# A change to a kernel

A Trainium2 kernel in Tile. Each change is traced through the code before it is run; then its result is given, and at the end why.

## The inputs

From the reference program:

~~~python
D_MODEL = 1024
BATCH = 1
SEQ = 1024
DEPTH = 2
DEC_BATCH = 8
DEC_SEQ = 4
PAST_LEN = 8192
PAGE_SIZE = 128
D_INNER = 2 * D_MODEL
LRU_BLOCK = 128
LRU_HEADS = D_INNER // LRU_BLOCK
LRU_CONV_W = 4
LRU_C = 8.0
CCM_CONV_W = 31
N_LRU = (DEPTH + 1) // 2
N_CCM = DEPTH // 2
RMS_EPS = 1e-6
LN_EPS = 1e-5
kernel_name = 'hawk_conformer_hybrid_step'
_first_inputs = setup_inputs
_narrow_inputs = setup_inputs
~~~

The reference program's inputs, by name, type and shape:

~~~text
x_prompt: float32 [1, 1024, 1024]
x_sample: float32 [8, 4, 1024]
state_lru_conv: float32 [1, 8, 3, 2048]
state_lru_h: float32 [1, 8, 2048]
state_ccm_conv: float32 [1, 8, 30, 2048]
norm_g: float32 [2, 1024]
final_norm_g: float32 [1024]
lru_w_in: float32 [1, 1024, 4096]
lru_conv_w: float32 [1, 4, 2048]
lru_conv_b: float32 [1, 2048]
lru_w_a: float32 [1, 16, 128, 128]
lru_b_a: float32 [1, 2048]
lru_w_i: float32 [1, 16, 128, 128]
lru_b_i: float32 [1, 2048]
lru_lam: float32 [1, 2048]
lru_w_out: float32 [1, 2048, 1024]
ccm_w_in: float32 [1, 1024, 6144]
ccm_b_in: float32 [1, 6144]
ccm_dw_w: float32 [1, 31, 2048]
ccm_dw_b: float32 [1, 2048]
ccm_ln_g: float32 [1, 2048]
ccm_ln_b: float32 [1, 2048]
ccm_w_out: float32 [1, 2048, 1024]
ccm_b_out: float32 [1, 1024]
~~~

## The kernel

This version passes the check below. Parts that the changes do not touch are left out, as marked.

~~~python
import numpy as np
import concourse.bacc as bacc
import concourse.bass as bass
import concourse.tile as tile
from concourse import mybir
from concourse.bass_utils import run_bass_kernel_spmd
F = mybir.dt.float32
FR = mybir.dt.float32r
AF = mybir.ActivationFunctionType
OP = mybir.AluOpType
AX = mybir.AxisListType
D = 1024
DI = 2048
NP = 1024
NB, NS = 8, 4
NT = NP + NB * NS
C = 352
NCH = NT // C
KD, KI = D // 128, DI // 128
W0, W1 = 4, 31
SLOT = 1088
NSLOT = 42
NQUICK = 2
NSMALL = 9
NPRE = 30
PRE0 = 8
MM = 9
PER = 29.0
NSH = 4
NSPILL = 12
GRP = (3, 2, 1, 0)
SQD = ()
TLS = True
M0 = (0,5,8,9,9)
SHL = 10.0
PRED = 2
GLU = 3.0
SUB = (0, 128, 224)
RMS_EPS, LN_EPS = 1e-6, 1e-5
_W = [("norm_g", 2 * KD), ("final_g", KD), ("conv_w", KI * W0), ("conv_b", KI), ("b_a", KI), ("b_i", KI),
      ("lam", KI), ("b_in", 3 * KI), ("dw_b", KI), ("ln_g", KI), ("ln_b", KI), ("b_out", KD)]
_S = [("h0", KI * NB), ("hist0", KI * NB * (W0 - 1))]
_L = [("dw_w", KI * W1)]
def _offsets(parts):
    off, n = {}, 0
    for name, w in parts:
        off[name] = n
        n += w
    return off, n
OFF, PAR = _offsets(_W)
OFF_S, PAR_S = _offsets(_S)
def build(tc, xT, par_d, ps_d, pl_d, win0, wg, wout0, win1, wout1, hist1, hist1n,
# ... lines 53 to 57 left out
    with ctx:
        cp = ctx.enter_context(tc.tile_pool(name="consts", bufs=1))
        gp = ctx.enter_context(tc.tile_pool(name="small", bufs=NSMALL))
        qp = ctx.enter_context(tc.tile_pool(name="quick", bufs=NQUICK))
        sl = ctx.enter_context(tc.tile_pool(name="slots", bufs=NSLOT))
        pp = ctx.enter_context(tc.tile_pool(name="psum", bufs=4, space=bass.MemoryType.PSUM))
        px = {}
        def psum_pool(name, bufs):
            if "ctx" in px:
                px.pop("ctx").close()
            px["ctx"] = ExitStack()
            px["pool"] = px["ctx"].enter_context(tc.tile_pool(
                name=name, bufs=bufs, space=bass.MemoryType.PSUM, reuse_waits="tile"))
        psum_pool("aux", 4)
        dr = ctx.enter_context(tc.tile_pool(name="scratch", bufs=1, space=bass.MemoryType.DRAM))
        def slot(dt=F, name="s", n=SLOT):
            return sl.tile([128, SLOT], dt, tag="s", name=name)[:, :n]
        def quick(name, n=SLOT):
            return qp.tile([128, SLOT], F, tag="q", name=name)[:, :n]
        def small(dt=F, name="g", n=C):
            return gp.tile([128, C], dt, tag="g", name=name)[:, :n]
        def bank(name="mm"):
            return pp.tile([128, 512], F, tag="mm", name=name)
        def aux(name):
            return px["pool"].tile([128, 512], F, tag="aux", name=name)
        def bank2(name):
            return px["pool"].tile([128, 1024], F, tag="cv", name=name)
        def cs(c):
            return slice(c * C, c * C + C)
        ev = []
        def at(t, fn, *a):
            ev.append((t, len(ev), fn, a))
        def flush():
            for _, _, fn, a in sorted(ev, key=lambda e: e[:2]):
                fn(*a)
            ev.clear()
        par = cp.tile([128, PAR], F, name="par")
        ident = cp.tile([128, 128], F, name="ident")
        ones = cp.tile([128, 1], F, name="ones")
        avg = cp.tile([128, 128], F, name="avg")
        c8 = cp.tile([128, 2, KI], F, name="c8")
        st_conv = cp.tile([128, KI, (NB + 1) * (W0 - 1)], F, name="st_conv")
        st_h = cp.tile([128, KI, NB + 1], F, name="st_h")
        sm = cp.tile([128, 64], F, name="sm")
        x1d = dr.tile([KD, 128, NT], F, name="x1d")
        zd = dr.tile([KI, 128, NT], F, name="zd")
        od = dr.tile([KI, 128, NT], F, name="od")
        ones_r = cp.tile([1, 128], FR, name="ones_r")
        nss = cp.tile([128, NB * NS], F, name="nss")
        wld = dr.tile([NPRE, 128, D], F, name="wld")
        lay = {}
        def P(name, i, n=1):
            if name in OFF_S:
                return lay[0][:, OFF_S[name] + i:OFF_S[name] + i + n]
            if name == "dw_w":
                return lay[1][:, i:i + n]
            return par[:, OFF[name] + i:OFF[name] + i + n]
        seq = []
        B = {}
# ... lines 117 to 119 left out
        def w_load(n):
            while state["load"] <= n and state["load"] < len(seq):
                i = state["load"]
                raws[i] = slot(name=f"wraw{i}_", n=1024)
                sp.dma_start(raws[i], seq[i])
                if i in early:
                    lows[i] = slot(name=f"wlow{i}_", n=1024)
                    sp.dma_start(lows[i], wld[early[i]])
                state["load"] += 1
        def w_conv(n, split=False):
            while state["conv"] <= n and state["conv"] < len(seq):
                i = state["conv"]
# ... lines 132 to 142 left out
        def w_use(n, ahead=1):
            w_conv(n + ahead)
            w_load(n + ahead + 1)
            return hls[n]
        def mm(ps, terms):
            n = len(terms)
            for i, (wh, wl, ah, al) in enumerate(terms):
                pe.matmul(ps, wh, ah, start=(i == 0), stop=False)
                pe.matmul(ps, wh, al, start=False, stop=False)
                pe.matmul(ps, wl, ah, start=False, stop=(i == n - 1))
        def in_terms(w, hn, c):
            h, l = w
            return [(h[:, k * 128:k * 128 + 128], l[:, k * 128:k * 128 + 128],
                     hn[k][0][:, cs(c)], hn[k][1][:, cs(c)]) for k in range(KD)]
        def rstd(accs, dim, eps, i):
            st = aux("st")
            for s, o in enumerate(SUB):
                for q, a in enumerate(accs):
                    pe.matmul(st[:, s:s + 1], a[:, o:o + 128], ones, start=(q == 0), stop=(q == len(accs) - 1))
            v, y, u = (sm[:, 12 * i + 3 * q:12 * i + 3 * q + 3] for q in range(3))
            dve.tensor_scalar(v, st[:, 0:3], 1.0 / dim, eps, op0=OP.mult, op1=OP.add)
            return newton(v, y, u)
        def newton(v, y, u):
            act.activation(u, v, AF.Sqrt)
            dve.reciprocal(y, u)
            dve.tensor_mul(u, y, y)
            dve.tensor_mul(u, u, v)
            dve.tensor_scalar(u, u, -0.5, 1.5, op0=OP.mult, op1=OP.add)
            dve.tensor_mul(y, y, u)
            return y
        def bcast(y, out):
            for s, o in enumerate(SUB):
                pe.transpose(out[:, o:o + 128], y[:, s:s + 1].to_broadcast([128, 128]), ident)
        def sumsq(a, xs, first, add):
            if first:
                act.activation(a, xs, AF.Square)
            else:
                q = small(name="sq")
                act.activation(q, xs, AF.Square)
                add.tensor_add(a, a, q)
        x1 = []
        hn0, hn1 = [], []
        seq += [win0[0], win0[KI], win0[1], win0[KI + 1]]
        for s in range(2, KI - 1):
            seq += [win0[s], win0[KI + s]]
            if s == 3:
                seq += [wout0[0, 0], wout0[0, 1]]
            elif 4 <= s < KI - 2:
                seq.append(wout0[s // 2 - 1, s % 2])
        seq += [win0[KI - 1], wout0[6, 0], win0[2 * KI - 1], wout0[6, 1], wout0[7, 0], wout0[7, 1]]
        n0 = len(seq)
        order = []
        order += [(q, j) for j in range(5) for q in "gv"]
        zn = 0
        for j in range(5, KI):
            order += [("g", j), ("v", j)]
            if (j - 5) % 4 != 3:
                order.append(("z", zn))
                zn += 1
        order += [("z", j) for j in range(zn, KI)]
        order = [(q, (j + 4 * GRP[0]) % KI if q == "z" else j) for q, j in order]
        seq += [win1[{"g": KI, "v": 0, "z": 2 * KI}[q] + j] for q, j in order]
        for g in range(4):
            seq += [wout1[GRP[g], o] for o in range(4)]
        early.update((n0 + PRE0 + q, q) for q in range(NPRE))
        def pre_load(i):
            r = B["pre", i] = quick("pre", 1024)
            sp.dma_start(r, seq[i])
        def pre_low(i):
            r = B.pop(("pre", i))
            h = slot(FR, "preh", 1024)
            act.activation(h, r, AF.Copy)
            (dve if early[i] % PRED == PRED - 1 else pool).tensor_sub(r, r, h.bitcast(F))
            sp.dma_start(wld[early[i]], r)
        x1.extend(slot(name=f"x1_{k}", n=NT) for k in range(KD))
        pool.dma_start(par, par_d)
        for c in range(NCH):
            for k in range(KD):
                sp.dma_start(x1[k][:, cs(c)], xT[k][:, cs(c)])
            if c < 2:
                w_load(2 * c + 1)
            if c == 0:
                lay[0] = cp.tile([128, KI * W1 + KI], F, tag="lay", name="lay0")
        pool.dma_start(lay[0][:, :PAR_S], ps_d)
        pool.memset(ones, 1.0)
        pool.memset(avg, 1.0 / DI)
        act.activation(ones_r, avg[0:1, :], AF.Copy, scale=float(DI))
        pool.memset(ident, 0.0)
        pool.affine_select(ident, ident, pattern=[[-1, 128]], compare_op=OP.not_equal, fill=1.0,
                           base=0, channel_multiplier=1)
        hn0.extend((slot(FR, "hh", NT), slot(FR, "hl", NT)) for _ in range(KD))
        def rms_sum(c, i, add, k=None):
            if i < 2:
                B["acc", c, i] = small(name="acc")
            sumsq(B["acc", c, i % 2], x1[i if k is None else k][:, cs(c)], i < 2, add)
        def rms_stat(c):
            y = rstd([B.pop(("acc", c, 0)), B.pop(("acc", c, 1))], D, RMS_EPS, c)
            B["pb", c] = aux("pb")
            bcast(y, B["pb", c])
        def hn_mul(c, k, g0):
            t_ = B["hn", c, k] = small(name="hn")
            dve.scalar_tensor_tensor(t_, x1[k][:, cs(c)], P("norm_g", g0 + k), B["pb", c][:, :C],
                                     op0=OP.mult, op1=OP.mult)
        def hn_high(hn, c, k):
            act.activation(hn[k][0][:, cs(c)], B["hn", c, k], AF.Copy)
        def hn_low(hn, c, k, eng):
            eng.tensor_sub(hn[k][1][:, cs(c)], B.pop(("hn", c, k)), hn[k][0][:, cs(c)].bitcast(F))
        def ev_hn(t_, hn, c, g0, step):
            for k in range(KD):
                at(t_ + step * k, hn_mul, c, k, g0)
                at(t_ + step * k + 0.5, hn_high, hn, c, k)
                at(t_ + step * k + 2 * step + 0.1, hn_low, hn, c, k, dve if k % 2 else pool)
        for c, b in enumerate((3.0, 13.0, 23.0)):
            for k in range(KD):
                at(b + 0.45 * k, rms_sum, c, k, dve)
            at(b + 5.0, rms_stat, c)
            if c == 0:
                at(b + 5.1, w_conv, 0, True)
                at(b + 9.0, w_conv, 1, True)
            ev_hn(b + 7.2, hn0, c, 0, 0.6)
        def softplus():
            lam = P("lam", 0, KI)
            lt = small(name="lt")
            L_ = [lt[:, q * KI:q * KI + KI] for q in range(8)]
            act.activation(L_[0], lam, AF.Abs)
            act.activation(L_[1], L_[0], AF.Sigmoid, scale=-1.0)
            dve.tensor_scalar(L_[2], L_[1], -1.0, 2.0, op0=OP.mult, op1=OP.add)
            dve.reciprocal(L_[3], L_[2])
            dve.tensor_mul(L_[4], L_[1], L_[3])
            dve.tensor_mul(L_[5], L_[4], L_[4])
            dve.tensor_scalar(L_[6], L_[5], 2.0 / 17, 2.0 / 15, op0=OP.mult, op1=OP.add)
            for q in range(6, -1, -1):
                dve.tensor_mul(L_[6], L_[6], L_[5])
                dve.tensor_scalar(L_[6], L_[6], 2.0 / (2 * q + 1), None, op0=OP.add)
            dve.tensor_mul(L_[6], L_[6], L_[4])
            dve.tensor_scalar(L_[7], lam, -1.0, 0.0, op0=OP.mult, op1=OP.max)
            dve.tensor_add(L_[6], L_[6], L_[7])
            dve.tensor_scalar(c8[:, 0], L_[6], 8.0, None, op0=OP.mult)
            dve.tensor_scalar(c8[:, 1], L_[6], -8.0, None, op0=OP.mult)
        def sv(ap, n):
            return ap.rearrange("p (b t) -> p b t", t=n)
        def xb_unit(s, wi, c):
            w_ = w_use(wi)
            if c == 0:
                B["pad", s] = slot(name=f"pad{s}", n=NP + 3 + NB * 7)
                pad = B["pad", s]
                pool.memset(pad[:, 0:3], 0.0)
                pool.tensor_copy(sv(pad[:, NP + 3:], 7)[:, :, 0:3], sv(P("hist0", s * NB * 3, NB * 3), 3))
            ps = bank(f"xp{s}_{c}_")
            mm(ps[:, :C], in_terms(w_, hn0, c))
            B["ps", "x", s, c] = ps
        def xb_evac(s, c):
            pad, ps = B["pad", s], B.pop(("ps", "x", s, c))
            if c < NCH - 1:
                act.activation(pad[:, 3 + c * C:3 + c * C + C], ps[:, :C], AF.Copy)
            else:
                n = NP - c * C
                act.activation(pad[:, 3 + c * C:3 + NP], ps[:, :n], AF.Copy)
                act.activation(sv(pad[:, NP + 3:], 7)[:, :, 3:7], sv(ps[:, n:C], NS), AF.Copy)
        def conv0(s, k):
# ... lines 303 to 320 left out
            del B["pad", s], B["acc", s]
        def split(key, src, lo):
            h, l = slot(FR, f"{key[0]}h{key[1]}", NT), slot(FR, f"{key[0]}l{key[1]}", NT)
            act.activation(h, src, AF.Copy)
            lo.tensor_sub(l, src, h.bitcast(F))
            B[key] = (h, l)
        def xc_split(s):
            split(("xcs", s), B["xc", s], dve)
        def gate_w(s):
            r = small(name="graw", n=256)
            sp.dma_start(r, wg[s])
            h = small(FR, "gwh", 256)
            l = small(FR, "gwl", 256)
            act.activation(h, r, AF.Copy)
            pool.tensor_sub(l, r, h.bitcast(F))
            B["gw", s] = (h, l)
        def z_unit(s, wi, c):
            ps = bank(f"zp{s}_{c}_")
            mm(ps[:, :C], in_terms(w_use(wi), hn0, c))
            B["ps", "z", s, c] = ps
        def z_evac(s, c):
            ps = B.pop(("ps", "z", s, c))
            if c == 0:
                B["zs", s] = slot(name=f"zs{s}", n=NT)
            act.activation(B["zs", s][:, cs(c)], ps[:, :C], AF.Silu)
        def gate_unit(s, u):
            g, c = divmod(u, NCH)
            h, l = B["gw", s]
            xh, xl = B["xcs", s]
            ps = aux(f"gp{s}_{u}_")[:, :C]
            mm(ps, [(h[:, g * 128:g * 128 + 128], l[:, g * 128:g * 128 + 128], xh[:, cs(c)], xl[:, cs(c)])])
            if c == 0:
                B["ri"[g], s] = slot(name=f"{'ri'[g]}{s}", n=NT)
            act.activation(B["ri"[g], s][:, cs(c)], ps, AF.Sigmoid, bias=P("b_a" if g == 0 else "b_i", s))
            if u == 2 * NCH - 1:
                del B["gw", s], B["xcs", s]
        def chain(s, q):
            r, i = B["r", s], B["i", s]
            smp = slice(NP, NT, NS)
# ... lines 360 to 396 left out
            else:
                if s < KI - 1:
                    split(("gs", s), B["zs", s], pool)
                del B["zs", s], B["r", s], B["i", s]
        def out_unit(ws, k, c):
            ps = bank(f"op{ws[0][0]}_{k}_{c}_")
            terms = []
            for p, wi in ws:
                h, l = hls[wi]
                for kk in range(2):
                    o = kk * 512 + k % 4 * 128
                    gh, gl = B["gs", 2 * p + kk]
                    terms.append((h[:, o:o + 128], l[:, o:o + 128], gh[:, cs(c)], gl[:, cs(c)]))
            mm(ps[:, :C], terms)
            B["ps", "o", k, c] = ps
        def out_evac(k, c):
            ps = B.pop(("ps", "o", k, c))
            dve.tensor_add(x1[k][:, cs(c)], ps[:, :C], x1[k][:, cs(c)])
        UNIT = 3.585
        t = 16.5
        wi = 0
        def ev_in(f, g, s, c):
            nonlocal t
            at(t, f, s, wi, c)
            t += UNIT
            at(t, g, s, c)
        def ev_conv(s):
            for k in range(W0):
                at(t + 0.3 + 1.25 * k, conv0, s, k)
            at(t + 5.4, xc_split, s)
            at(t + 6, gate_w, s)
        def ev_xb(s):
            nonlocal wi
            for c in range(NCH):
                ev_in(xb_unit, xb_evac, s, c)
            wi += 1
            ev_conv(s)
        def ev_z(s):
            nonlocal wi
            for c in range(NCH):
                ev_in(z_unit, z_evac, s, c)
            wi += 1
        def ev_out(p, hf):
            nonlocal t, wi
            at(t, w_use, wi)
            for ob in range(4):
                for c in range(NCH):
                    at(t, out_unit, [(p, wi)], hf * 4 + ob, c)
                    t += UNIT / 4
                    at(t, out_evac, hf * 4 + ob, c)
            wi += 1
        def ev_gate(s):
            nonlocal t
            for u in range(2 * NCH):
                at(t, gate_unit, s, u)
                t += 0.45
            ds_ = (0.5, 1.6, 4.8, 6.6, 7.2, 8.4, 9.8) if s < KI - 1 else (0.5, 1.6, 4.8, 6.6, 7.2, 10.9, 11.0)
            for q, d in enumerate(ds_):
                at(t + d, chain, s, q)
        for c in range(NCH):
            if c < NCH - 1:
                for n, (f, g) in enumerate(((xb_unit, xb_evac), (z_unit, z_evac)) * 2):
                    wi = n
                    ev_in(f, g, n // 2, c)
            else:
                for n, f, g in ((0, xb_unit, xb_evac), (2, xb_unit, xb_evac), (1, z_unit, z_evac),
                                (3, z_unit, z_evac)):
                    wi = n
                    ev_in(f, g, n // 2, c)
                    if n % 2 == 0:
                        ev_conv(n // 2)
        at(t, softplus)
        wi = 4
        ev_xb(2)
        ev_gate(0)
        ev_z(2)
        ev_gate(1)
        ev_xb(3)
        ev_gate(2)
        ev_z(3)
        ev_out(0, 0)
        ev_out(0, 1)
        ev_gate(3)
        for s in range(4, KI - 1):
            ev_xb(s)
            ev_z(s)
            if s < KI - 2:
                ev_out(s // 2 - 1, s % 2)
            ev_gate(s)
        for q in range(NPRE):
            tq = 130.0 + (t - 130.0) * q / NPRE
            at(tq, pre_load, n0 + PRE0 + q)
            at(tq + 6.0, pre_low, n0 + PRE0 + q)
        ev_xb(KI - 1)
        ev_out(6, 0)
        ev_gate(KI - 1)
        ev_z(KI - 1)
        for q in range(3):
            at(t - 9 + 3 * q, w_conv, wi + q)
        t += 2.0
        def new_hn1():
            hn1.extend((slot(FR, "hh", NT), slot(FR, "hl", NT)) for _ in range(KD))
        def spill_x1(k):
            sp.dma_start(x1d[k], x1[k])
        for c in range(NCH):
            for i in range(KD):
                k = (i + 4) % KD
                at(t, out_unit, [(6, wi), (7, wi + 2)] if k >= 4 else [(7, wi + 1)], k, c)
                t += UNIT / 2 if k >= 4 else UNIT / 4
                at(t, out_evac, k, c)
                at(t + 0.4, rms_sum, c, i, dve if i % 2 else pool, k)
            at(t + 1.5, rms_stat, c)
            if c == 0:
                at(t + 3, new_hn1)
            ev_hn(t + 4, hn1, c, KD, 0.75)
        for k in range(KD):
            at(t + 12, spill_x1, k)
        wi += 3
        assert wi == n0
        def l1_unit(q, j, wi, c):
            ps = bank(f"{q}p{j}_{c}_")
            mm(ps[:, :C], in_terms(w_use(wi), hn1, c))
            B["ps", q, j, c] = ps
        def l1_evac(q, j, c):
            ps = B.pop(("ps", q, j, c))
            if c == 0 and (q, j) not in B:
                B[q, j] = slot(name=f"{q}{j}", n=NT)
            o = B[q, j][:, cs(c)]
# ... lines 525 to 532 left out
        def glu(j):
            v, g = B.pop(("v", j)), B.pop(("g", j))
            cpad = B["c", j] = slot(name=f"cpad{j}", n=NP + W1 - 1)
            spad = B["s", j] = small(name=f"spad{j}", n=272)
            s3 = sv(spad, W1 - 1 + NS)
            sp.dma_start(s3[:, :, 0:W1 - 1], sv(hist1[j], W1 - 1))
            dve.memset(cpad[:, 0:W1 - 1], 0.0)
            dve.tensor_mul(s3[:, :, W1 - 1:], sv(v[:, NP:], NS), sv(g[:, NP:], NS))
            dve.tensor_mul(cpad[:, W1 - 1:], v[:, :NP], g[:, :NP])
            act.dma_start(o_cp[j], cpad[:, NP:])
            act.dma_start(o_cs[j].rearrange("p (b t) -> p b t", t=NS), s3[:, :, W1 - 1:])
        M = list(M0) + [MM] * (KI - len(M0))
        def dw(j, k, n=1):
            return P("dw_w", j * W1 + k, n)
        def prod(j, k):
            p = slot(name=f"part{j}_", n=NP) if k == 0 else quick(f"prod{j}_{k}", NP)
            act.activation(p, B["c", j][:, k:k + NP], AF.Identity, scale=dw(j, k),
                           bias=P("dw_b", j) if k == 0 else 0.0)
            if k == 0:
                B["part", j] = p
            else:
                pool.tensor_add(B["part", j], B["part", j], p)
        def tap(j, k):
            x = B["c", j][:, k:k + NP]
            if k == M[j]:
                B["cps", j] = bank2(f"cv{j}_")
                if j < 2:
                    for h in (0, 512):
                        pe.matmul(B["cps", j][:, h:h + 512], ones_r, hn1[0][0][0:1, h:h + 512], start=True, stop=True)
                if k == 0:
                    dve.tensor_scalar(B["cps", j], x, dw(j, k), P("dw_b", j), op0=OP.mult, op1=OP.add)
                    return
                y = B.pop(("part", j))
            else:
                y = B["cps", j]
            if k == W1 - 1:
                B["o", j] = slot(name=f"co{j}", n=NT)
                o = B["o", j][:, :NP]
            else:
                o = B["cps", j]
            dve.scalar_tensor_tensor(o, x, dw(j, k), y, op0=OP.mult, op1=OP.add)
            if k == W1 - 1:
                del B["cps", j], B["c", j]
        def smp_mul(j):
            t_ = B["st", j] = slot(name=f"smp{j}", n=NB * NS * W1)
            s_, w = B.pop(("s", j)), dw(j, 0, W1)
            win = bass.AP(tensor=s_.tensor, offset=s_.offset, ap=[s_.ap[0], [W1 - 1 + NS, NB], [1, NS], [1, W1]])
            wb = bass.AP(tensor=w.tensor, offset=w.offset, ap=[w.ap[0], [0, NB], [0, NS], [1, W1]])
            pool.tensor_mul(t_.rearrange("p (b t w) -> p b t w", b=NB, t=NS), win, wb)
        def smp_red(j):
            o = B["o", j][:, NP:]
            dve.tensor_reduce(o, B.pop(("st", j)).rearrange("p (n w) -> p n w", w=W1), axis=AX.X, op=OP.add)
            if j < NSH:
                dve.tensor_scalar(o, o, P("dw_b", j), None, op0=OP.add)
            else:
                dve.scalar_tensor_tensor(o, o, P("dw_b", j), nss, op0=OP.add, op1=OP.add)
        def csum(j):
            if j == 1:
                B["sum"] = slot(name="sum", n=NT)
                pool.tensor_add(B["sum"], B["o", 0], B["o", 1])
            elif j:
                pool.tensor_add(B["sum"], B["sum"], B["o", j])
        def shift_make():
            r = B["nsr"] = slot(FR, "nsr", NT)
            for c in range(NCH):
                ps = bank(f"sh{c}_")
                pe.matmul(ps[0:1, :C], avg[:, 0:1], B["sum"][:, cs(c)], start=True, stop=True)
                act.activation(r[0:1, cs(c)], ps[0:1, :C], AF.Copy, scale=-float(KI // NSH))
        def shift_wide():
            n = B["nsb"] = slot(name="nsb", n=NT)
            for c in range(NCH):
                ps = bank(f"sw{c}_")
                pe.matmul(ps[:, :C], ones_r, B["nsr"][0:1, cs(c)], start=True, stop=True)
                act.activation(n[:, cs(c)], ps[:, :C], AF.Copy)
            pool.tensor_copy(nss, n[:, NP:])
            dve.scalar_tensor_tensor(B["sum"], n, float(NSH), B["sum"], op0=OP.mult, op1=OP.add)
        def shift_sub(j):
            dve.tensor_add(B["o", j], B["o", j], B["nsb"])
            if j == NSH - 1:
                del B["nsb"]
        def shift_mm(j):
            for h in (0, 512):
                pe.matmul(B["cps", j][:, h:h + 512], ones_r, B["nsr"][0:1, h:h + 512], start=False, stop=True,
                          skip_group_check=True)
            if j == KI - 1:
                del B["nsr"]
        def square(j):
            if j == 0:
                q = B["ssq"] = slot(name="ssq", n=NT)
            else:
                q = quick("sq", NT)
            act.activation(q, B["o", j], AF.Square)
            if j == KI - 1:
                B["sq"] = q
            elif j:
                (dve if j in SQD else pool).tensor_add(B["ssq"], B["ssq"], q)
            if j < NSPILL:
                sp.dma_start(od[j], B.pop(("o", j)))
        t1 = t
        ready = {}
        def l1_begin():
            lay[1] = cp.tile([128, KI * W1 + KI], F, tag="lay", name="lay1")
            sp.dma_start(lay[1][:, :KI * W1], pl_d)
            sp.dma_start(o_lconv, st_conv.rearrange("p a b -> p (a b)"))
            sp.dma_start(o_lh, st_h.rearrange("p a b -> p (a b)"))
        at(t1 + 4, l1_begin)
        at(t1 + 20, psum_pool, "conv", 2)
        at(t1 + 200, lambda: sp.dma_start(o_ch, hist1n))
        for c in range(NCH):
            for n, (q, j) in enumerate(order[:2]):
                at(t, l1_unit, q, j, wi + n, c)
                t += UNIT
                at(t, l1_evac, q, j, c)
        ready[0] = t
        wi += 2
        for q, j in order[2:]:
            for c in range(NCH):
                at(t, l1_unit, q, j, wi, c)
                t += UNIT
                at(t, l1_evac, q, j, c)
            wi += 1
            if q == "v":
                ready[j] = t
        t_in = t
        S = t1 + 24.0
        t_s = S + PER * (NSH + 1) + 3.5 + SHL
        at(t_s, shift_make)
        at(t_s + 3.5, shift_wide)
        for j in range(KI):
            gl = ready[j] + (GLU if j > 3 else 0.6)
            st = max(S + PER * j, gl + 1.4)
            lead = min(PER, st - gl - 1.4)
            at(gl, glu, j)
            for k in range(M[j]):
                at(st - lead + (lead - 2.0) * k / M[j], prod, j, k)
            at(st + 1.0, smp_mul, j)
            n = W1 - M[j]
            for k in range(M[j], W1):
                f = 2.0 * (k - M[j]) / n
                at(st + PER * (f if j < KI - 1 or f < 1 else 1 + (f - 1) * 0.55), tap, j, k)
            end = st + PER * (2 if j < KI - 1 else 1.55)
            at(end - 0.01, smp_red, j)
            if j < KI - 1:
                at(end + 0.5, csum, j)
            if j < NSH:
                at(t_s + 7 + 3 * j, shift_sub, j)
                at(t_s + 8.5 + 3 * j, square, j)
            else:
                at(max(t_s + 6, st + 0.25 * PER), shift_mm, j)
                at(end + 1, square, j)
        E = end
        wb = n0 + 3 * KI
        x2, nhl = [], {}
        def ln_mu(c):
            if c == 0:
                B["mub"], B["rb"] = slot(name="mub", n=NT), slot(name="rb", n=NT)
            m = aux("mu")
            pe.matmul(m[:, :C], avg, B["sum"][:, cs(c)], start=True, stop=False)
            pe.matmul(m[:, :C], avg, B["o", KI - 1][:, cs(c)], start=False, stop=True)
            act.activation(B["mub"][:, cs(c)], m[:, :C], AF.Copy)
        def ln_stat(c):
            st = aux("st")
            for q, accs in enumerate(((B["ssq"], B["sq"]), (B["sum"], B["o", KI - 1]))):
                for s, o in enumerate(SUB):
                    for i, a in enumerate(accs):
                        pe.matmul(st[:, 3 * q + s:3 * q + s + 1], a[:, c * C + o:c * C + o + 128], ones,
                                  start=(i == 0), stop=(i == 1))
            v, y, u = (sm[:, 12 * c + 3 * q:12 * c + 3 * q + 3] for q in range(3))
            dve.tensor_scalar(u, st[:, 3:6], 1.0 / DI, None, op0=OP.mult)
            dve.tensor_scalar(v, st[:, 0:3], 1.0 / DI, LN_EPS, op0=OP.mult, op1=OP.add)
            dve.tensor_mul(u, u, u)
            dve.tensor_sub(v, v, u)
            B["y", c] = newton(v, y, u)
        def ln_bcast(c):
            m = aux("pb")
            bcast(B.pop(("y", c)), m)
            act.activation(B["rb"][:, cs(c)], m[:, :C], AF.Copy)
        def n_cols(j, c):
            return slice(0, NT) if c is None else cs(c)
        def n_place(j, c):
            if c is None:
                return slot(FR, f"nh{j}", NT), slot(FR, f"nl{j}", NT)
            if j % 4 == 0:
                for q in range(3):
                    nhl[c, q] = slot(FR, f"n{c}_", NT)
            return tuple(nhl[c, q // 3][:, cs(q % 3)] for q in (2 * (j % 4), 2 * (j % 4) + 1))
        def n_at(j, c):
            if ("at", j, None) in nhl:
                return tuple(q[:, cs(c)] for q in nhl["at", j, None])
            return nhl["at", j, c]
        def n_load(j, c):
            if c is None:
                B["z", j, c] = quick("zr", NT)
                sp.dma_start(B["z", j, c], zd[j])
            else:
                q = j % 4
                if q == 0:
                    B["zr"] = quick("zr", NT)
                z = B["z", j, c] = B["zr"][:, cs(q)] if q < 3 else small(name="zr")
                sp.dma_start(z, zd[j][:, cs(c)])
            if j < NSPILL and ("o", j) not in B:
                B["o", j] = slot(name=f"co{j}", n=NT)
                sp.dma_start(B["o", j], od[j])
        def n_ctr(j, c):
            d, w = B["o", j][:, n_cols(j, c)], n_cols(j, c)
            dve.tensor_sub(d, d, B["mub"][:, w])
            dve.tensor_mul(d, d, B["rb"][:, w])
        def n_silu(j, c):
            d = B["o", j][:, n_cols(j, c)]
            act.activation(d, d, AF.Silu, scale=P("ln_g", j), bias=P("ln_b", j))
        def n_gate(j, c):
            d = B["o", j][:, n_cols(j, c)]
            dve.tensor_mul(d, d, B.pop(("z", j, c)))
        def n_high(j, c):
            nhl["at", j, c] = n_place(j, c)
            act.activation(nhl["at", j, c][0], B["o", j][:, n_cols(j, c)], AF.Copy)
        def n_low(j, c, eng):
            h, l = nhl["at", j, c]
            eng.tensor_sub(l, B["o", j][:, n_cols(j, c)], h.bitcast(F))
            if c is None or c == NCH - 1:
                del B["o", j]
        def ev_n(t_, j, c, step=1.3):
            at(t_, n_ctr, j, c)
            at(t_ + 0.3 * step, n_silu, j, c)
            at(t_ + 1.1 * step, n_gate, j, c)
            at(t_ + 1.5 * step, n_high, j, c)
            at(t_ + 2.3 * step, n_low, j, c, dve if j % 2 else pool)
        def x2_load(ob, c):
            if c == 0:
                x2.append(slot(name=f"x2_{ob}", n=NT))
            sp.dma_start(x2[ob][:, cs(c)], x1d[ob][:, cs(c)])
        def y_unit(i, ob, c, w):
            h, l = hls[w]
            ps = B["ps", "y", ob, c] = bank(f"yp{i}_{ob}_{c}_")
            terms = []
            for kk in range(4):
                f = kk * 256 + ob % 2 * 128
                terms.append((h[:, f:f + 128], l[:, f:f + 128]) + n_at(4 * GRP[i] + kk, c))
            mm(ps[:, :C], terms)
        def y_evac(i, ob, c):
            ps, x = B.pop(("ps", "y", ob, c)), x2[ob][:, cs(c)]
            if i == 0:
                dve.scalar_tensor_tensor(x, ps[:, :C], P("b_out", ob), x, op0=OP.add, op1=OP.add)
            else:
                dve.tensor_add(x, ps[:, :C], x)
        def y_sum(c, ob, add):
            if ob < 2:
                B["acc", c, ob] = small(name="acc")
            sumsq(B["acc", c, ob % 2], x2[ob][:, cs(c)], ob < 2, add)
        def y_out(c, ob):
            x = x2[ob][:, cs(c)]
            dve.scalar_tensor_tensor(x, x, P("final_g", ob), B["pb", c][:, :C], op0=OP.mult, op1=OP.mult)
            (sp if ob % 2 else act).dma_start(yT[ob][:, cs(c)], x)
        at(E, psum_pool, "fin", 4)
        YU = UNIT / 2
        t = max(t_in, E + 15.5)
        at(E + 0.5, ln_mu, 0)
        at(E + 1.5, ln_stat, 0)
        at(E + 2, ln_mu, 1)
        at(E + 2.2, ln_mu, 2)
        at(E + 5, ln_bcast, 0)
        at(E + 5.1, ln_stat, 1)
        at(E + 5.2, ln_stat, 2)
        at(E + 9, ln_bcast, 1)
        at(E + 9, ln_bcast, 2)
        for c in range(NCH):
            b = max(E + 6.0, t - 9.5)
            for kk in range(4):
                j = 4 * GRP[0] + kk
                at(b - 8, n_load, j, c)
                ev_n(b + 1.8 * kk, j, c)
            for ob in range(KD):
                at(t - 4 + 0.2 * ob, x2_load, ob, c)
            for ob in range(KD):
                if c == 0 and ob % 2 == 0:
                    at(t - 3.0, w_conv, wb + ob // 2)
                at(t, y_unit, 0, ob, c, wb + ob // 2)
                t += YU
                at(t, y_evac, 0, ob, c)
        for i in range(1, 4):
            for kk in range(4):
                j = 4 * GRP[i] + kk
                q = t - (43.0 if i > 1 else 28.0) + (9.0 if i > 1 else 5.5) * kk
                at(q - 6, n_load, j, None)
                ev_n(q, j, None, 3.0)
            if i < 3:
                for ob in range(KD):
# ... lines 820 to 834 left out
            def stat(c):
                y = rstd([B.pop(("acc", c, 0)), B.pop(("acc", c, 1))], D, RMS_EPS, c)
                B["pb", c] = aux("pb")
                bcast(y, B["pb", c])
# ... lines 839 to 843 left out
def _cm(v):
    v = np.asarray(v)
    n = v.shape[-1] // 128
    v = v.reshape(v.shape[:-1] + (n, 128))
    r = v.ndim
    return v.transpose((r - 1, r - 2) + tuple(range(r - 2))).reshape(128, -1)
def _slabs(w):
    n = w.shape[1] // 128
    return np.ascontiguousarray(w.reshape(KD, 128, n, 128).transpose(2, 1, 0, 3)).reshape(n, 128, D)
def kernel(**a):
# ... lines 854 to 884 left out
    args = {k: nc.dram_tensor(k, v.shape, F, kind="ExternalInput").ap() for k, v in ins.items()}
    args.update({k: nc.dram_tensor(k, s, F, kind="ExternalOutput").ap() for k, s in outs.items()})
# ... lines 887 to 902 left out
~~~

## The check

Each version is built for the chip and then run in the instruction-level simulator with its race detector on. The run must end, and the outputs must be finite and agree with the reference within bounds. A version can fail by a data race, a semaphore race, a deadlock, NaN or inf, wrong values, a read of memory that it has not written, or a refusal by the build. The simulator fills memory that was never written with NaN and refuses most reads of bytes that still belong to an earlier tile. Tile gives a tile its slot at its first write; tiles of one tag take their slots in the order in which the code first writes them, while other ready work may be reordered; a deadlock over slots is found when the kernel is built.

## Change 1, to the kernel above

~~~diff
--- before.py
+++ after.py
@@ -25,7 +25,7 @@
 NPRE = 30
 PRE0 = 8
 MM = 9
-PER = 29.0
+PER = 30.0
 NSH = 4
 NSPILL = 12
 GRP = (3, 2, 1, 0)
@@ -35,6 +35,28 @@
 SHL = 10.0
 PRED = 2
 GLU = 3.0
+DBG = 0
+W1E = ()
+NF = 2
+HNT = 4
+BCT = 3.4
+SU_T = 19.0
+SU_SUM = (3.0, 14.2, 27.0)
+SU_STAT = (8.2, 20.0, 33.0)
+SU_BC = (11.5, 23.0, 36.0)
+SU_HN = (12.2, 25.0, 38.0)
+SU_W = (9.0, 11.3, 16.0, 18.5)
+SU_ST = 0.7
+HST = 1.0
+LATE = {0: 5, 15: 8}
+LNL = 13.0
+EARLY = 1.3
+STEADY = 1.0
+FIRST = "X2 G0 Z2 G1 X3 Z3 G2 O0 O1 G3".split()
+FINAL = "X14 X15 G14 Z14 O12 G15 Z15".split()
+PREA = 0
+PREB = -25
+WCE = 9
 SUB = (0, 128, 224)
 RMS_EPS, LN_EPS = 1e-6, 1e-5
 _W = [("norm_g", 2 * KD), ("final_g", KD), ("conv_w", KI * W0), ("conv_b", KI), ("b_a", KI), ("b_i", KI),
@@ -183,13 +205,14 @@
         x1 = []
         hn0, hn1 = [], []
         seq += [win0[0], win0[KI], win0[1], win0[KI + 1]]
-        for s in range(2, KI - 1):
-            seq += [win0[s], win0[KI + s]]
-            if s == 3:
-                seq += [wout0[0, 0], wout0[0, 1]]
-            elif 4 <= s < KI - 2:
-                seq.append(wout0[s // 2 - 1, s % 2])
-        seq += [win0[KI - 1], wout0[6, 0], win0[2 * KI - 1], wout0[6, 1], wout0[7, 0], wout0[7, 1]]
+        steps = [(c, int(n)) for c, n in ((q[0], q[1:]) for q in FIRST)]
+        for s in range(4, KI - 2):
+            steps += [("X", s), ("Z", s), ("O", s - 2), ("G", s)]
+        steps += [(c, int(n)) for c, n in ((q[0], q[1:]) for q in FINAL)]
+        for c, n in steps:
+            if c != "G":
+                seq.append({"X": lambda: win0[n], "Z": lambda: win0[KI + n], "O": lambda: wout0[n // 2, n % 2]}[c]())
+        seq += [wout0[6, 1], wout0[7, 1], wout0[7, 0]]
         n0 = len(seq)
         order = []
         order += [(q, j) for j in range(5) for q in "gv"]
@@ -231,14 +254,15 @@
         pool.affine_select(ident, ident, pattern=[[-1, 128]], compare_op=OP.not_equal, fill=1.0,
                            base=0, channel_multiplier=1)
         hn0.extend((slot(FR, "hh", NT), slot(FR, "hl", NT)) for _ in range(KD))
-        def rms_sum(c, i, add, k=None):
-            if i < 2:
+        def rms_sum(c, i, add, k=None, accs=2):
+            if i < accs:
                 B["acc", c, i] = small(name="acc")
-            sumsq(B["acc", c, i % 2], x1[i if k is None else k][:, cs(c)], i < 2, add)
+            sumsq(B["acc", c, i % accs], x1[i if k is None else k][:, cs(c)], i < accs, add)
         def rms_stat(c):
-            y = rstd([B.pop(("acc", c, 0)), B.pop(("acc", c, 1))], D, RMS_EPS, c)
+            B["y", c] = rstd([B.pop(("acc", c, i)) for i in range(2) if ("acc", c, i) in B], D, RMS_EPS, c)
+        def rms_bcast(c):
             B["pb", c] = aux("pb")
-            bcast(y, B["pb", c])
+            bcast(B.pop(("y", c)), B["pb", c])
         def hn_mul(c, k, g0):
             t_ = B["hn", c, k] = small(name="hn")
             dve.scalar_tensor_tensor(t_, x1[k][:, cs(c)], P("norm_g", g0 + k), B["pb", c][:, :C],
@@ -252,14 +276,14 @@
                 at(t_ + step * k, hn_mul, c, k, g0)
                 at(t_ + step * k + 0.5, hn_high, hn, c, k)
                 at(t_ + step * k + 2 * step + 0.1, hn_low, hn, c, k, dve if k % 2 else pool)
-        for c, b in enumerate((3.0, 13.0, 23.0)):
+        for c in range(NCH):
             for k in range(KD):
-                at(b + 0.45 * k, rms_sum, c, k, dve)
-            at(b + 5.0, rms_stat, c)
-            if c == 0:
-                at(b + 5.1, w_conv, 0, True)
-                at(b + 9.0, w_conv, 1, True)
-            ev_hn(b + 7.2, hn0, c, 0, 0.6)
+                at(SU_SUM[c] + 0.5 * k, rms_sum, c, k, dve, None, 1)
+            at(SU_STAT[c], rms_stat, c)
+            at(SU_BC[c], rms_bcast, c)
+            ev_hn(SU_HN[c], hn0, c, 0, SU_ST)
+        for n, b in enumerate(SU_W):
+            at(b, w_conv, n)
         def softplus():
             lam = P("lam", 0, KI)
             lt = small(name="lt")
@@ -413,8 +437,9 @@
             ps = B.pop(("ps", "o", k, c))
             dve.tensor_add(x1[k][:, cs(c)], ps[:, :C], x1[k][:, cs(c)])
         UNIT = 3.585
-        t = 16.5
+        t = SU_T
         wi = 0
+        z_end, z_wait = {0, 1}, []
         def ev_in(f, g, s, c):
             nonlocal t
             at(t, f, s, wi, c)
@@ -436,6 +461,10 @@
             for c in range(NCH):
                 ev_in(z_unit, z_evac, s, c)
             wi += 1
+            z_end.add(s)
+            for i, (tq, b, q) in enumerate(z_wait):
+                at(max(tq, t + 0.5 + 0.5 * i), chain, b, q)
+            z_wait.clear()
         def ev_out(p, hf):
             nonlocal t, wi
             at(t, w_use, wi)
@@ -451,8 +480,12 @@
                 at(t, gate_unit, s, u)
                 t += 0.45
             ds_ = (0.5, 1.6, 4.8, 6.6, 7.2, 8.4, 9.8) if s < KI - 1 else (0.5, 1.6, 4.8, 6.6, 7.2, 10.9, 11.0)
+            f = EARLY if s < 4 else STEADY if s < KI - 1 else 1.0
             for q, d in enumerate(ds_):
-                at(t + d, chain, s, q)
+                if q < 5 or s in z_end:
+                    at(t + d * f, chain, s, q)
+                else:
+                    z_wait.append((t + d * f, s, q))
         for c in range(NCH):
             if c < NCH - 1:
                 for n, (f, g) in enumerate(((xb_unit, xb_evac), (z_unit, z_evac)) * 2):
@@ -467,33 +500,19 @@
                         ev_conv(n // 2)
         at(t, softplus)
         wi = 4
-        ev_xb(2)
-        ev_gate(0)
-        ev_z(2)
-        ev_gate(1)
-        ev_xb(3)
-        ev_gate(2)
-        ev_z(3)
-        ev_out(0, 0)
-        ev_out(0, 1)
-        ev_gate(3)
-        for s in range(4, KI - 1):
-            ev_xb(s)
-            ev_z(s)
-            if s < KI - 2:
-                ev_out(s // 2 - 1, s % 2)
-            ev_gate(s)
+        for i, (c, n) in enumerate(steps):
+            if i == len(FIRST):
+                t_pre = t
+            {"X": ev_xb, "Z": ev_z, "G": ev_gate, "O": lambda n: ev_out(n // 2, n % 2)}[c](n)
         for q in range(NPRE):
-            tq = 130.0 + (t - 130.0) * q / NPRE
+            tq = t_pre + PREA + (t + PREB - t_pre - PREA) * q / NPRE
             at(tq, pre_load, n0 + PRE0 + q)
             at(tq + 6.0, pre_low, n0 + PRE0 + q)
-        ev_xb(KI - 1)
-        ev_out(6, 0)
-        ev_gate(KI - 1)
-        ev_z(KI - 1)
         for q in range(3):
-            at(t - 9 + 3 * q, w_conv, wi + q)
+            at(t - WCE + 3 * q, w_conv, wi + q)
         t += 2.0
+        for q, d in enumerate(W1E):
+            at(t + d, w_conv, n0 + q)
         def new_hn1():
             hn1.extend((slot(FR, "hh", NT), slot(FR, "hl", NT)) for _ in range(KD))
         def spill_x1(k):
@@ -501,14 +520,15 @@
         for c in range(NCH):
             for i in range(KD):
                 k = (i + 4) % KD
-                at(t, out_unit, [(6, wi), (7, wi + 2)] if k >= 4 else [(7, wi + 1)], k, c)
+                at(t, out_unit, [(6, wi), (7, wi + 1)] if k >= 4 else [(7, wi + 2)], k, c)
                 t += UNIT / 2 if k >= 4 else UNIT / 4
                 at(t, out_evac, k, c)
                 at(t + 0.4, rms_sum, c, i, dve if i % 2 else pool, k)
             at(t + 1.5, rms_stat, c)
+            at(t + BCT, rms_bcast, c)
             if c == 0:
                 at(t + 3, new_hn1)
-            ev_hn(t + 4, hn1, c, KD, 0.75)
+            ev_hn(t + HNT, hn1, c, KD, HST)
         for k in range(KD):
             at(t + 12, spill_x1, k)
         wi += 3
@@ -552,6 +572,20 @@
                 B["part", j] = p
             else:
                 pool.tensor_add(B["part", j], B["part", j], p)
+        def late(j, k):
+            first = k == W1 - LATE[j]
+            p = slot(name=f"late{j}_", n=NP) if first else quick(f"prod{j}_{k}", NP)
+            act.activation(p, B["c", j][:, k:k + NP], AF.Identity, scale=dw(j, k))
+            if first:
+                B["late", j] = p
+            else:
+                pool.tensor_add(B["late", j], B["late", j], p)
+        def merge(j):
+            ps, p = B.pop(("cps", j)), B.pop(("late", j))
+            B["o", j] = slot(name=f"co{j}", n=NT)
+            for w in (slice(0, C), slice(C, NP)) if j == KI - 1 else (slice(0, NP),):
+                dve.tensor_add(B["o", j][:, w], ps[:, w], p[:, w])
+            del B["c", j]
         def tap(j, k):
             x = B["c", j][:, k:k + NP]
             if k == M[j]:
@@ -610,6 +644,13 @@
             dve.tensor_add(B["o", j], B["o", j], B["nsb"])
             if j == NSH - 1:
                 del B["nsb"]
+        def last(w):
+            if w.start == 0:
+                B["sq"] = quick("sq", NT)
+            o, q, eng = B["o", KI - 1][:, w], B["sq"][:, w], dve if w.start == 0 else pool
+            act.activation(q, o, AF.Square)
+            eng.tensor_add(B["sum"][:, w], B["sum"][:, w], o)
+            eng.tensor_add(B["ssq"][:, w], B["ssq"][:, w], q)
         def shift_mm(j):
             for h in (0, 512):
                 pe.matmul(B["cps", j][:, h:h + 512], ones_r, B["nsr"][0:1, h:h + 512], start=False, stop=True,
@@ -622,9 +663,7 @@
             else:
                 q = quick("sq", NT)
             act.activation(q, B["o", j], AF.Square)
-            if j == KI - 1:
-                B["sq"] = q
-            elif j:
+            if j:
                 (dve if j in SQD else pool).tensor_add(B["ssq"], B["ssq"], q)
             if j < NSPILL:
                 sp.dma_start(od[j], B.pop(("o", j)))
@@ -639,13 +678,13 @@
         at(t1 + 20, psum_pool, "conv", 2)
         at(t1 + 200, lambda: sp.dma_start(o_ch, hist1n))
         for c in range(NCH):
-            for n, (q, j) in enumerate(order[:2]):
+            for n, (q, j) in enumerate(order[:NF]):
                 at(t, l1_unit, q, j, wi + n, c)
                 t += UNIT
                 at(t, l1_evac, q, j, c)
         ready[0] = t
-        wi += 2
-        for q, j in order[2:]:
+        wi += NF
+        for q, j in order[NF:]:
             for c in range(NCH):
                 at(t, l1_unit, q, j, wi, c)
                 t += UNIT
@@ -666,11 +705,18 @@
             for k in range(M[j]):
                 at(st - lead + (lead - 2.0) * k / M[j], prod, j, k)
             at(st + 1.0, smp_mul, j)
-            n = W1 - M[j]
-            for k in range(M[j], W1):
-                f = 2.0 * (k - M[j]) / n
-                at(st + PER * (f if j < KI - 1 or f < 1 else 1 + (f - 1) * 0.55), tap, j, k)
-            end = st + PER * (2 if j < KI - 1 else 1.55)
+            nl = LATE.get(j, 0)
+            n = W1 - M[j] - nl
+            end = st + 2 * PER * (n + (nl > 0)) / (W1 - MM)
+            if j == KI - 1 and end > st + PER:
+                end = st + PER + 0.55 * (end - st - PER)
+            for k in range(M[j], W1 - nl):
+                x = st + 2 * PER * (k - M[j]) / (W1 - MM)
+                at(x if j < KI - 1 or x < st + PER else st + PER + 0.55 * (x - st - PER), tap, j, k)
+            for k in range(nl):
+                at(st + 1.5 + (end - st - 3.0) * k / nl, late, j, W1 - nl + k)
+            if nl:
+                at(end - 0.3, merge, j)
             at(end - 0.01, smp_red, j)
             if j < KI - 1:
                 at(end + 0.5, csum, j)
@@ -679,34 +725,40 @@
                 at(t_s + 8.5 + 3 * j, square, j)
             else:
                 at(max(t_s + 6, st + 0.25 * PER), shift_mm, j)
-                at(end + 1, square, j)
+                if j < KI - 1:
+                    at(end + 1, square, j)
         E = end
+        if DBG: print("nominal t1 %.1f S %.1f E %.1f t_in %.1f" % (t1, S, E, t_in))
         wb = n0 + 3 * KI
         x2, nhl = [], {}
         def ln_mu(c):
-            if c == 0:
-                B["mub"], B["rb"] = slot(name="mub", n=NT), slot(name="rb", n=NT)
-            m = aux("mu")
-            pe.matmul(m[:, :C], avg, B["sum"][:, cs(c)], start=True, stop=False)
-            pe.matmul(m[:, :C], avg, B["o", KI - 1][:, cs(c)], start=False, stop=True)
-            act.activation(B["mub"][:, cs(c)], m[:, :C], AF.Copy)
-        def ln_stat(c):
-            st = aux("st")
-            for q, accs in enumerate(((B["ssq"], B["sq"]), (B["sum"], B["o", KI - 1]))):
+            m = B["mu", c] = aux("mu")
+            pe.matmul(m[:, :C], avg, B["sum"][:, cs(c)], start=True, stop=True)
+        def ln_sums(c):
+            st = B["st", c] = bank("st")
+            for q, a in enumerate((B["ssq"], B["sum"])):
                 for s, o in enumerate(SUB):
-                    for i, a in enumerate(accs):
-                        pe.matmul(st[:, 3 * q + s:3 * q + s + 1], a[:, c * C + o:c * C + o + 128], ones,
-                                  start=(i == 0), stop=(i == 1))
-            v, y, u = (sm[:, 12 * c + 3 * q:12 * c + 3 * q + 3] for q in range(3))
-            dve.tensor_scalar(u, st[:, 3:6], 1.0 / DI, None, op0=OP.mult)
-            dve.tensor_scalar(v, st[:, 0:3], 1.0 / DI, LN_EPS, op0=OP.mult, op1=OP.add)
+                    pe.matmul(st[:, 3 * q + s:3 * q + s + 1], a[:, c * C + o:c * C + o + 128], ones,
+                              start=True, stop=True)
+        def ln_stat(cl):
+            w = 3 * len(cl)
+            v, y, u = (sm[:, (9 if cl[0] else 0) + w * q:(9 if cl[0] else 0) + w * q + w] for q in range(3))
+            for i, c in enumerate(cl):
+                st = B.pop(("st", c))
+                dve.tensor_scalar(u[:, 3 * i:3 * i + 3], st[:, 3:6], 1.0 / DI, None, op0=OP.mult)
+                dve.tensor_scalar(v[:, 3 * i:3 * i + 3], st[:, 0:3], 1.0 / DI, LN_EPS, op0=OP.mult, op1=OP.add)
+                B["y", c] = y[:, 3 * i:3 * i + 3]
             dve.tensor_mul(u, u, u)
             dve.tensor_sub(v, v, u)
-            B["y", c] = newton(v, y, u)
+            newton(v, y, u)
         def ln_bcast(c):
-            m = aux("pb")
+            m = B["pb", c] = aux("pb")
             bcast(B.pop(("y", c)), m)
-            act.activation(B["rb"][:, cs(c)], m[:, :C], AF.Copy)
+        def ln_keep(c):
+            if "rb" not in B:
+                B["mub"], B["rb"] = slot(name="mub", n=NT), slot(name="rb", n=NT)
+            act.activation(B["mub"][:, cs(c)], B.pop(("mu", c))[:, :C], AF.Copy)
+            act.activation(B["rb"][:, cs(c)], B.pop(("pb", c))[:, :C], AF.Copy)
         def n_cols(j, c):
             return slice(0, NT) if c is None else cs(c)
         def n_place(j, c):
@@ -735,8 +787,10 @@
                 sp.dma_start(B["o", j], od[j])
         def n_ctr(j, c):
             d, w = B["o", j][:, n_cols(j, c)], n_cols(j, c)
-            dve.tensor_sub(d, d, B["mub"][:, w])
-            dve.tensor_mul(d, d, B["rb"][:, w])
+            dve.tensor_sub(d, d, B["mu", 0][:, :C] if c == 0 else B["mub"][:, w])
+        def n_scale(j, c):
+            d, w = B["o", j][:, n_cols(j, c)], n_cols(j, c)
+            dve.tensor_mul(d, d, B["pb", 0][:, :C] if c == 0 else B["rb"][:, w])
         def n_silu(j, c):
             d = B["o", j][:, n_cols(j, c)]
             act.activation(d, d, AF.Silu, scale=P("ln_g", j), bias=P("ln_b", j))
@@ -751,8 +805,9 @@
             eng.tensor_sub(l, B["o", j][:, n_cols(j, c)], h.bitcast(F))
             if c is None or c == NCH - 1:
                 del B["o", j]
-        def ev_n(t_, j, c, step=1.3):
-            at(t_, n_ctr, j, c)
+        def ev_n(t_, j, c, step=1.3, lead=0.0):
+            at(t_ - lead, n_ctr, j, c)
+            at(t_, n_scale, j, c)
             at(t_ + 0.3 * step, n_silu, j, c)
             at(t_ + 1.1 * step, n_gate, j, c)
             at(t_ + 1.5 * step, n_high, j, c)
@@ -785,22 +840,30 @@
             (sp if ob % 2 else act).dma_start(yT[ob][:, cs(c)], x)
         at(E, psum_pool, "fin", 4)
         YU = UNIT / 2
-        t = max(t_in, E + 15.5)
-        at(E + 0.5, ln_mu, 0)
-        at(E + 1.5, ln_stat, 0)
-        at(E + 2, ln_mu, 1)
-        at(E + 2.2, ln_mu, 2)
-        at(E + 5, ln_bcast, 0)
-        at(E + 5.1, ln_stat, 1)
-        at(E + 5.2, ln_stat, 2)
-        at(E + 9, ln_bcast, 1)
-        at(E + 9, ln_bcast, 2)
+        t = max(t_in, E + LNL)
+        at(E, last, slice(0, C))
+        at(E + 0.1, last, slice(C, NT))
+        at(E + 1.2, ln_mu, 0)
+        at(E + 1.3, ln_sums, 0)
+        at(E + 3.0, ln_stat, (0,))
+        at(E + 3.5, ln_mu, 1)
+        at(E + 3.6, ln_sums, 1)
+        at(E + 5.0, ln_bcast, 0)
+        at(E + 5.1, ln_sums, 2)
+        at(E + 9, ln_stat, (1, 2))
+        at(E + 11, ln_bcast, 1)
+        at(E + 12, ln_keep, 1)
+        at(E + 14.2, ln_mu, 2)
+        at(E + 14.3, ln_bcast, 2)
+        at(E + 15, ln_keep, 2)
         for c in range(NCH):
-            b = max(E + 6.0, t - 9.5)
+            b = max(E + 5.5, t - 8.5)
             for kk in range(4):
                 j = 4 * GRP[0] + kk
                 at(b - 8, n_load, j, c)
-                ev_n(b + 1.8 * kk, j, c)
+                ev_n(b + 1.0 * kk, j, c, lead=2.2 - 0.3 * kk)
+            if c == 0:
+                at(b + 8.5, ln_keep, 0)
             for ob in range(KD):
                 at(t - 4 + 0.2 * ob, x2_load, ob, c)
             for ob in range(KD):
~~~

### Trace

1. Hunks in diff order.
 - Constants: PER 29 to 30, LATE, the SU_* times, FIRST/FINAL.
 - `seq` is built from `steps`; the last three slabs are reordered.
 - `rms_sum` takes `accs`; `rms_stat` is split from `rms_bcast` (tags g and aux, `sm`).
 - Startup times change; `w_conv(2)` and `w_conv(3)` become events too.
 - `z_wait` delays `chain` q=5,6.
 - The layer-0 loop is driven by `steps`; pre-load times move.
 - The last out projection swaps `wi+1` and `wi+2`.
 - `late`/`merge` are new (tags s and q, PSUM cv); tap times change.
 - `last` replaces `square(15)`.
 - LayerNorm tail: `mu`/`pb` stay in aux banks, `st` moves to tag mm, `ln_keep` is new, and `n_scale` is split from `n_ctr`.

2. Does `seq` agree with `wi`? The X and Z steps cover 2..15, 14 each. The O steps are O0, O1, O2..O11 and O12, which is 13. With 4 opening slabs and 3 closing ones that gives 4+28+13+3 = 48. `wi` starts at 4, gains 41, then 3, so `assert wi == n0` holds. O12 is `wout0[6,0]`; the tail is [6,1], [7,1], [7,0]. `[(6, wi), (7, wi + 1)] if k >= 4 else [(7, wi + 2)]` names those halves. The lambdas are called at once, so the late-bound `n` is right.

3. Is each gate product made before its out unit? O2 needs 2 and 3: `chain(3,6)` runs at gate end + 9.8*1.3 = 12.7, while X4 and Z4 take 21.5. In the tail, G14 precedes Z14, so `z_wait` holds (14,5) and (14,6), which run 0.5 and 1.0 after Z14 ends. O12 uses pair 6 (12, 13), finished earlier. G15 precedes Z15; its deferred steps run at max(10.9, 11.25) and max(11.0, 11.755) after the gate. The final out units start at 10.755+2 = 12.755. Much of `chain` is left out, including the wiring of q=0..4; the old s=15 schedule already ran q=5 just after the z block. The printed order holds.

4. Startup. With `accs=1` only `("acc", c, 0)` exists, and the filtered list in `rms_stat` accepts that. c=0: sums 3.0 to 6.5, stat 8.2, bcast 11.5, hn 12.2 to 17.1, last low part 18.6; the first unit is at SU_T=19. c=1: last low 31.4, units at 33.3. c=2: 44.4 against 47.7. `w_load(1)` and `w_load(3)` have issued before any `w_conv` event. `w_conv` is partly left out; its arguments are slabs already loaded.

5. End of layer 0: bcast at t+3.4, hn at t+4 with step 1.0, so the last low part is at t1+13.1. The first c=2 unit is at t1+4*3.585 = t1+14.3. The aux pool closes at t1+20, after the last `hn_mul` at t1+11. Each write precedes its read.

6. Conv taps, with S = t1+24. j=0: M=0, nl=5, n=26; taps k=0..25 at S+2.73k, the last at S+68.2; end S+73.6; merge S+73.3. j=1: M=5, taps S+30 to S+98.2. j=2 starts at S+60. Does tag cv, with two tiles, hold this? At S+60 `cps0` and `cps1` are both live, and `tap(2,8)` is the first write of `cps2`. In code order it comes before taps 23..25 of j=0 and `merge(0)`. This is a third tile asking for two slots. j=3 at S+90 repeats it with `cps1` and `cps2`; j=4 at S+120 ties with the last tap of j=2, which has the lower event index.

7. Is step 6 a deadlock? A cycle needs `cps0`'s remaining accessors to depend on `tap(2,8)`. Taps 23..25 read `B["c", 0]` and `cps0`. `merge(0)` adds `late0` and a new `co0` in tag s. `late(0,k)` needs a quick tile, whose neighbours are the products of j=2 and j=3; these need only their pad and Pool adds. None reads `cps2`. Tile lets other ready work pass a blocked first write, so `cps0` drains and `cps2` follows.

 Does `co0` find a slot of 42? Near t1+97: hn1 16, cpads 0..3 4, parts 2, late 1, smp 1, g/v 2, so 26, leaving 16 for weights and any tile not counted. The weight pipeline is partly in `w_conv`, so the sum cannot be finished, but no required chain runs through `cps2`. For j=1 and j=3 the same reasoning applies. The cost visible here is delay.

8. Are `late` and `merge` right? j=0 convolves k=0..25 in PSUM with the bias from `tensor_scalar`, and k=26..30 in `late` with none: 31 taps, one bias. j=15: prod 0..8 (bias at k=0), taps 9..22, late 23..30. `merge` reads one PSUM and one SBUF operand; the Trainium skill's PSUM page allows VectorE one PSUM tensor input. `last` slices 0..352 and 352..1056 lie inside NT, and `smp_red` at end-0.01 follows `merge` at end-0.3. For j=0 and j=15 `B["c", j]` is deleted only in `merge`, after the last late read.

9. `shift_mm` still adds by `start=False` onto DVE data, so the written bits must be set on both cv buffers. `cps0` and `cps1` are live together, hence distinct, and each gets its `start=True` matmul when j<2. The skill's PSUM page says engine writes leave the bits alone. Both stay set in whichever buffer a later j takes.

10. Times at the end. j=15: st = t1+474; raw end is st+40.9, compressed to st+36.0; E = t1+510. t_in = 48*10.755 = t1+516.2, so t = E+13 and b = E+5.5. `csum(14)` is at t1+504.5, `square(14)` at t1+505, both before `last`. `last` adds o15 into sum and ssq, so removing the second matmul operand loses nothing.

11. Aux, four tiles: mu0 E+1.2, mu1 E+3.5, pb0 E+5.0, pb1 E+11. `ln_keep(1)` at E+12 frees two, `ln_keep(0)` at b+8.5 = E+14 frees the others, and only then mu2 (E+14.2) and pb2. `n_ctr` for c=0 starts at E+3.3 after mu0; `n_scale` at E+5.5 after pb0, the last at E+8.5, before the pop. For c=1 `n_ctr` is at about E+16.6, after its keep; c=2 at about E+31; whole-row groups start at E+28, after all three keeps. No unwritten column of `mub` or `rb` is read.

12. `ln_stat((1, 2))` uses `sm` columns 9..26, `(0,)` uses 0..8: disjoint, inside 64. The `st` tiles take at most three mm banks together and are freed at E+3 and E+9, leaving one for the z units ending at E+6.2. Quick tiles: `zr` at E-2.5 and `sq` at E fit two slots, and the next `zr` is at E+10.8.

13. Weighing. No wrong index, unwritten read or illegal operand appears. The riskiest access is the first write of `cps2` with both cv slots held; it is closed by the absence of any dependency of `merge(0)`, `late` or taps 23..25 on it. What remains is slot pressure that left-out lines hide; a failure would most likely be a slot deadlock at build. The forecast is a pass.

Verdict before the run: it passes the check (chance of passing: 73 in 100).

### Result

The version passed the check.

## Why change 1 passed

A near version read memory that it had not written, or went out of bounds:

~~~text
RuntimeError: Attempt to read data for sbuf tensor mub_11729 (id: 1061) accessed memory that's potentially conflicting with
  - ssq_8289 (line 79, 
~~~

From that version to this one (the hunks that bear on the fault; 12 others are left out):

~~~diff
--- before.py
+++ after.py
@@ -733,5 +756,5 @@
             bcast(B.pop(("y", c)), m)
         def ln_keep(c):
-            if c == 0:
+            if "rb" not in B:
                 B["mub"], B["rb"] = slot(name="mub", n=NT), slot(name="rb", n=NT)
             act.activation(B["mub"][:, cs(c)], B.pop(("mu", c))[:, :C], AF.Copy)
@@ -765,8 +788,8 @@
         def n_ctr(j, c):
             d, w = B["o", j][:, n_cols(j, c)], n_cols(j, c)
-            dve.tensor_sub(d, d, B["mub"][:, w] if c is None else B["mu", c][:, :C])
+            dve.tensor_sub(d, d, B["mu", 0][:, :C] if c == 0 else B["mub"][:, w])
         def n_scale(j, c):
             d, w = B["o", j][:, n_cols(j, c)], n_cols(j, c)
-            dve.tensor_mul(d, d, B["rb"][:, w] if c is None else B["pb", c][:, :C])
+            dve.tensor_mul(d, d, B["pb", 0][:, :C] if c == 0 else B["rb"][:, w])
         def n_silu(j, c):
             d = B["o", j][:, n_cols(j, c)]
@@ -830,14 +853,16 @@
         at(E + 9, ln_stat, (1, 2))
         at(E + 11, ln_bcast, 1)
+        at(E + 12, ln_keep, 1)
+        at(E + 14.2, ln_mu, 2)
+        at(E + 14.3, ln_bcast, 2)
+        at(E + 15, ln_keep, 2)
         for c in range(NCH):
             b = max(E + 5.5, t - 8.5)
-            if c == 2:
-                at(b - 4, ln_mu, 2)
-                at(b - 3.9, ln_bcast, 2)
             for kk in range(4):
                 j = 4 * GRP[0] + kk
                 at(b - 8, n_load, j, c)
                 ev_n(b + 1.0 * kk, j, c, lead=2.2 - 0.3 * kk)
-            at(b + 8.5, ln_keep, c)
+            if c == 0:
+                at(b + 8.5, ln_keep, 0)
             for ob in range(KD):
                 at(t - 4 + 0.2 * ob, x2_load, ob, c)
~~~

The fragile place is the whole-row read `B["mub"][:, w]` in `n_ctr` when `c is None`. It takes all 1056 columns, so all three `ln_keep` calls must come first in the code's order.

In the near version `at(b + 8.5, ln_keep, c)` sat in the c loop. Each chunk advances `t` by 8 × 1.7925 = 14.34. With t0 the first `y_unit` time, `ln_keep(2)` came at t0+28.68. Group 1 starts its whole-row `n_ctr` at t0+43.02-28 = t0+15.02, then at 20.52 and 26.02. Columns 704 to 1055 of `mub` were still unwritten. The message fits: the read of `mub` met bytes of `ssq`, likely the slot's earlier tile.

This version puts the keeps at E+12 (chunk 1), E+14 (chunk 0) and E+15 (chunk 2). The first whole-row read is at E+28.02. `if "rb" not in B` creates the tiles because chunk 1 is now kept first. `B["mu", 0]` and `B["pb", 0]` still serve chunk 0 from PSUM, while chunks 1 and 2 read the kept rows from about E+16.6 and E+31.0.

The rule comes from the check: bytes of an earlier tile must not be read. Ordering by `at` times comes from `flush`.

On a chip. No chip run of this version is shown, and a pass in the simulator leaves that open.

The trace in hindsight. The forecast was right. Step 11 decided it: "whole-row groups start at E+28, after all three keeps" is exactly what the near version broke. Step 13 ranked `cps2` as riskiest instead; the pass settles that no slot deadlock arose there.

Step 12's "at most three mm banks together", "leaving one", holds as a bound but is loose in the code's order. There `ln_stat((0,))` at E+3.0 makes the last reads of the first `st` before `ln_sums(1)` at E+3.6, so two are held and two remain.

Step 7's slot sum was unfinished and rested partly on the left-out `w_conv`. Its "smp 1" is false: `smp_mul(1)` comes at S+31 and `smp_mul(2)` at S+61, while `smp_red(0)` comes only at S+73.6, so three are live, the sum is 28 and 14 slots are left. It also omits the products of j=1, from S+21 to S+26.6, as neighbours of `late(0,k)`; the products of j=3 come only after the last `late(0,k)` at S+58. Step 3 left the early `chain` wiring unseen.

To carry over. When copies into a row tile are rescheduled per chunk, compare the time of the last chunk's copy with the first read of the whole row, chunk by chunk.
